# A change to a kernel

A Trainium2 kernel in raw Bass. Each change is traced through the code before it is run; then its result is given, and at the end why.

## The inputs

From the reference program:

~~~python
D_MODEL = 1024
BATCH = 1
SEQ = 1024
DEPTH = 1
MLSTM_HEADS = 4
MLSTM_HEAD_DIM = 256
MLSTM_WIDTH = MLSTM_HEADS * MLSTM_HEAD_DIM
MLSTM_CHUNK = 64
CONV_WIDTH = 4
ATTN_GROUPS = ((128, 1), (512, 4), (2048, 16))
N_GROUPS = len(ATTN_GROUPS)
HEADS_PER_GROUP = 4
ATTN_HEAD_DIM = 128
ATTN_HEADS = N_GROUPS * HEADS_PER_GROUP
ATTN_QKV_WIDTH = ATTN_HEADS * ATTN_HEAD_DIM
ATTN_OUT_WIDTH = HEADS_PER_GROUP * ATTN_HEAD_DIM
ROPE_DIM = ATTN_HEAD_DIM // 4
ROPE_THETA = 500000.0
EPS = 1e-6
IN_SPLITS = (MLSTM_WIDTH, MLSTM_WIDTH, MLSTM_WIDTH, MLSTM_WIDTH, MLSTM_HEADS, MLSTM_HEADS,
             ATTN_QKV_WIDTH, ATTN_QKV_WIDTH, ATTN_QKV_WIDTH, ATTN_OUT_WIDTH, D_MODEL, D_MODEL)
IN_WIDTH = sum(IN_SPLITS)
kernel_name = 'hybrid_mlstm_dilated_attn_block'
_drawn_inputs = setup_inputs
def setup_inputs(seed: int = 0) -> dict:
    key = jax.random.key(seed)
    ks = jax.random.split(key, 20)
    f32 = jnp.float32
    def nrm(k, shape, s):
        return jax.random.normal(k, shape, f32) * s
    x = nrm(ks[0], (BATCH, SEQ, D_MODEL), 1.0)
    c = nrm(ks[1], (BATCH, D_MODEL), 1.0)
    positions = (jax.random.randint(ks[2], (BATCH, 1), 0, 1024) + jnp.arange(SEQ)[None, :]).astype(jnp.int32)
    w_ada = nrm(ks[3], (DEPTH, D_MODEL, 3 * D_MODEL), D_MODEL ** -0.5)
    b_ada = nrm(ks[4], (DEPTH, 3 * D_MODEL), 0.02)
    g_norm = 1.0 + nrm(ks[5], (DEPTH, D_MODEL), 0.02)
    w_in = nrm(ks[6], (DEPTH, D_MODEL, IN_WIDTH), D_MODEL ** -0.5)
    b_igate = nrm(ks[7], (DEPTH, MLSTM_HEADS), 0.1)
    b_fgate = 3.0 + 3.0 * jax.random.uniform(ks[8], (DEPTH, MLSTM_HEADS), f32)
    w_conv = nrm(ks[9], (DEPTH, CONV_WIDTH, MLSTM_WIDTH), CONV_WIDTH ** -0.5)
    b_conv = nrm(ks[10], (DEPTH, MLSTM_WIDTH), 0.02)
    w_q_mlstm = nrm(ks[11], (DEPTH, MLSTM_HEADS, MLSTM_HEAD_DIM, MLSTM_HEAD_DIM), MLSTM_HEAD_DIM ** -0.5)
    w_k_mlstm = nrm(ks[12], (DEPTH, MLSTM_HEADS, MLSTM_HEAD_DIM, MLSTM_HEAD_DIM), MLSTM_HEAD_DIM ** -0.5)
    g_mlstm_head = 1.0 + nrm(ks[13], (DEPTH, MLSTM_HEADS, MLSTM_HEAD_DIM), 0.02)
    skip_mlstm = 1.0 + nrm(ks[14], (DEPTH, MLSTM_WIDTH), 0.02)
    w_out_mlstm = nrm(ks[15], (DEPTH, MLSTM_WIDTH, D_MODEL), MLSTM_WIDTH ** -0.5)
    w_out_attn = nrm(ks[16], (DEPTH, ATTN_OUT_WIDTH, D_MODEL), ATTN_OUT_WIDTH ** -0.5)
    w_out = nrm(ks[17], (DEPTH, D_MODEL, D_MODEL), D_MODEL ** -0.5)
    g_final = 1.0 + nrm(ks[18], (D_MODEL,), 0.02)
    return {'x': x, 'c': c, 'positions': positions, 'w_ada': w_ada, 'b_ada': b_ada,
            'g_norm': g_norm, 'w_in': w_in, 'b_igate': b_igate, 'b_fgate': b_fgate,
            'w_conv': w_conv, 'b_conv': b_conv, 'w_q_mlstm': w_q_mlstm, 'w_k_mlstm': w_k_mlstm,
            'g_mlstm_head': g_mlstm_head, 'skip_mlstm': skip_mlstm, 'w_out_mlstm': w_out_mlstm,
            'w_out_attn': w_out_attn, 'w_out': w_out, 'g_final': g_final}
def setup_inputs(seed=0):
    import zlib
    import numpy as np
    out = dict(_drawn_inputs(seed))
    spreads = {}
    factors = {'g_norm': 3.55,
     'b_igate': 64.0,
     'b_conv': 5.349,
     'g_mlstm_head': 64.0,
     'skip_mlstm': 24.437,
     'g_final': 8.685}
    for name, (base, spread) in spreads.items():
        noise = np.random.default_rng([zlib.crc32(name.encode()), seed]).standard_normal(out[name].shape)
        drawn = base * np.exp(spread * noise) if base else spread * noise
        out[name] = __import__('jax').numpy.asarray(drawn.astype(out[name].dtype))
    for name, factor in factors.items():
        out[name] = (out[name] * factor).astype(out[name].dtype)
    return out
~~~

## The kernel

This version passes the check below. Parts that the changes do not touch are left out, as marked.

~~~python
from contextlib import ExitStack
import numpy as np
import concourse.bass as bass
from concourse import mybir
F32, F32R, I32 = mybir.dt.float32, mybir.dt.float32r, mybir.dt.int32
ACT, ALU, AX = mybir.ActivationFunctionType, mybir.AluOpType, mybir.AxisListType
P = 128
D = 1024
S = 1024
KT = D // P
HALF = 512
HEADS, DH = 4, 256
NCH = S // P
# ... lines 14 to 39 left out
        self.eng, self.sem, self.n = eng, sem, 0
# ... lines 41 to 54 left out
def build(nc, a, out):
    with ExitStack() as top:
        def sem(name):
            return top.enter_context(nc.semaphore(name))
        def sb(name, shape, dt=F32, ctx=top):
            return ctx.enter_context(nc.sbuf_tensor(name, shape, dt))
        def dram(name, shape):
            return nc.dram_tensor(name, shape, F32, kind="Internal").ap()
        ps = top.enter_context(nc.psum_tensor("banks", [P, 8, HALF], F32))
        acc_d = dram("gate_products", [P, D])
# ... lines 65 to 74 left out
        with ExitStack() as ctx:
            w_sum = sb("w_sum", [P, HALF], F32, ctx)
        ident = sb("ident", [P, P])
# ... lines 78 to 87 left out
        with ExitStack() as ctx:
            raw_lo = sb("raw_lo", [P, KT, D], F32, ctx)
        h_lo = sb("h_lo", [P, KT, S], F32R)
        with ExitStack() as ctx:
            ring = buffers(sb, ctx, RING)
            with ExitStack() as inner:
                setting = buffers(sb, inner, SETTING)
# ... lines 95 to 104 left out
            with ExitStack() as inner:
                sums = {j: (sb(f"t{j}_hi", [P, KT // 2, HALF], F32R, inner), *split_in_place(sb, inner, f"t{j}_lo", [P, KT // 2, HALF]))
# ... lines 107 to 115 left out
        w_in, um_out = [[sem(f"{n}{b}") for b in range(2)] for n in ("w_in", "um_out")]
        kept = [sem("kept0"), sem("kept1")]
        tile_in = [sem(f"tile_in{k}") for k in range(KT + HEADS)]
        w_split, w_high, pool_s, proj = sem("w_split"), sem("w_high"), sem("pool_split"), sem("proj")
# ... lines 120 to 123 left out
        consts, t_raw, bw_split, dve_s, shared = sem("consts"), sem("t_raw"), sem("bw_split"), sem("dve_steps"), {}
        small_in, pos_in, g_ready, gate_read, x2_split, acc_out = (sem(n) for n in ("small_in", "pos_in", "g_ready", "gate_read", "x2_split", "acc_out"))
        def first_weights(sp, q):
            if q >= 2:
                sp.wait_ge(w_split, q + 1)
            sp.dma_start(ring["wraw"][:, q % 2, :], a["w_all"][q]).then_inc(w_in[q % 2], 16)
        stages = [setup(nc, a, sem, ps, locals()), mix(nc, a, sem, ps, locals()), merge(nc, a, sem, ps, locals()), finish(nc, a, out, sem, ps, locals())]
        block = top.enter_context(nc.Block())
        @block.sync
        def _(sp):
# ... lines 134 to 136 left out
        def _(pool):
# ... lines 138 to 140 left out
        def _(pe):
# ... lines 142 to 144 left out
        def _(act):
# ... lines 146 to 148 left out
        def _(dve):
            shared["step"] = Steps(dve, dve_s)
            for stage in stages:
                stage["vector"](dve)
def split_in_place(sb, ctx, name, shape):
    with ExitStack() as inner:
        raw = sb(name + "_raw", shape, F32, inner)
    return sb(name, shape, F32R, ctx), raw
def buffers(sb, ctx, table):
    return {name: sb(name, shape, dt, ctx) for name, shape, dt in table}
RING = [("wraw", [P, 2, D], F32), ("whi", [P, 2, D], F32R), ("wlo", [P, 2, D], F32R)]
SETTING = [
    ("s_wada", [P, NADA, D], F32),
    ("s_gw_raw", [P, KT, 64], F32), ("s_gw_hi", [P, KT, 64], F32R), ("s_gw_lo", [P, KT, 64], F32R),
# ... lines 163 to 169 stand in the diff
    ("qa", [P, 2, 2, S], F32),
    ("num1", [P, S], F32),
]
MIXING = [
    ("v1", [P, NCH, DH + 2], F32), ("og", [P, NCH, DH], F32),
    ("hc", [P, HEADS, 4, NCH], F32), ("gr", [P, P], F32), ("dec", [P, HEADS, NCH], F32),
    ("turn", [P, 2, 3 + S], F32),
    ("cv", [P, S], F32), ("sg", [P, S], F32), ("xc", [P, 2, S], F32),
    ("fold", [P, 2, 2, DH], F32R),
    ("sw", [P, 2, P], F32), ("kw", [P, 2, DH], F32), ("cst", [P, 2, DH + 1], F32),
    ("hin", [P, DH + 1], F32), ("hnb", [P, DH + 1], F32), ("small", [P, 4], F32), ("vr", [P, 6, NCH], F32),
    ("sm", [P, 2, 2, 2 * P], F32), ("pT", [P, 2, 2, P], F32), ("nm", [P, 2, 2], F32), ("acc", [P, D], F32), ("part", [P, HALF], F32),
# ... lines 182 to 187 left out
CLOSING = [("yg", [P, 2, D], F32), ("junk", [P, D], F32), ("row_stats", [P, 2, 7], F32)]
FINISHING = [
    ("m_hi", [P, 2, KT, P], F32R), ("m_lo", [P, 2, KT, P], F32R),
    ("gate", [P, D], F32), ("gf", [P, D], F32),
    ("bg", [P, D], F32), ("ones", [P, P], F32), ("x_rows", [P, 2, D], F32), ("y", [P, 2, D], F32),
]
def setup(nc, a, sem, ps, T):
    ident, zero, one, band, diag = T["ident"], T["zero"], T["one"], T["band"], T["diag"]
    h_hi, h_lo, x_raw = T["h_hi"], T["h_lo"], T["raw_lo"]
    m = T["mixing"]
    rc, gb, mprev, halfpi, cc = (m[n] for n in ("rc", "gb", "mprev", "halfpi", "cc"))
    starts = T["gating"]["g_starts"]
# ... lines 200 to 211 stand in the diff
    def sync(sp):
        sp.dma_start(crow[:, 0, :], a["c_row"].broadcast_to([P, D])).then_inc(c_in, 16)
        sp.dma_start(cc[:, 0, :], a["c_cols"]).then_inc(c_in, 16)
        T["first_weights"](sp, 0)
        for t in range(NCH):
# ... lines 217 to 224 stand in the diff
            sp.dma_start(wada[:, j % NADA, :], a["w_ada_cols"][j]).then_inc(ada_in[j % NADA], 16)
            if j in (6, 8):
                T["first_weights"](sp, j // 2 - 1)
    def gpsimd(pool):
        nc.gpsimd.memset(zero[:], 0.0).then_inc(setup_s, 1)
        nc.gpsimd.memset(ident[:], 0.0).then_inc(setup_s, 1)
        nc.gpsimd.memset(band[:], 0.0).then_inc(setup_s, 1)
        nc.gpsimd.memset(diag[:], 0.0).then_inc(setup_s, 1)
        nc.gpsimd.memset(halfpi[:], PI / 2).then_inc(setup_s, 1)
        nc.gpsimd.memset(starts[:], 1.0).then_inc(setup_s, 1)
        nc.gpsimd.memset(mprev[:], 0.0).then_inc(setup_s, 1)
        pool.wait_ge(setup_s, 7)
        nc.gpsimd.affine_select(out=ident[:], in_=ident[:], compare_op=ALU.not_equal, fill=1.0, base=0,
                                pattern=[[-1, P]], channel_multiplier=1).then_inc(consts, 1)
        nc.gpsimd.affine_select(out=band[:, 0:P], in_=band[:, 0:P], compare_op=ALU.is_ge, fill=NEG, base=0,
                                pattern=[[1, P]], channel_multiplier=-1).then_inc(consts, 1)
        nc.gpsimd.affine_select(out=band[:, P:], in_=band[:, P:], compare_op=ALU.is_ge, fill=NEG, base=0,
                                pattern=[[-1, P]], channel_multiplier=1).then_inc(consts, 1)
        nc.gpsimd.affine_select(out=diag[:], in_=diag[:], compare_op=ALU.is_ge, fill=NEG, base=0,
                                pattern=[[-1, P]], channel_multiplier=1).then_inc(consts, 1)
        nc.gpsimd.memset(starts[:, 0::P], 0.0).then_inc(consts, 1)
        nc.gpsimd.memset(one[:], 1.0).then_inc(consts, 1)
        pool.wait_ge(consts, 6)
        nc.gpsimd.memset(diag[64:128, 0:64], NEG).then_inc(consts, 1)
        pool.wait_ge(consts, 7)
        pool.sem_inc(w_split, 2)
        def weights(q):
            pool.wait_ge(w_in[q], 16)
            nc.gpsimd.tensor_tensor(whi[:, q, :], wraw[:, q, :], zero[:].broadcast_to([P, D]), ALU.add).then_inc(pool_s, 1)
# ... lines 254 to 261 stand in the diff
        nc.gpsimd.tensor_tensor(gw_lo[:], gw_raw[:], gw_hi[:].bitcast(F32), ALU.subtract).then_inc(gw_split, 1)
    def scalar(act):
        for b in range(2):
            act.sem_inc(T["kept"][b], 1)
        A = nc.scalar.activation
        act.dma_start(gn[:], a["g_cols"]).then_inc(small_in, 16)
        act.dma_start(bc[:], a["b_cols"]).then_inc(small_in, 16)
        act.dma_start(gb[:], a["gate_bias"]).then_inc(small_in, 16)
        act.dma_start(rc[:], a["rope_const"]).then_inc(small_in, 16)
        act.wait_ge(c_in, 32)
        A(crow[:, 1, :], crow[:, 0, :], ACT.Sigmoid).then_inc(c_sig, 1)
        A(cc[:, 1, :], cc[:, 0, :], ACT.Sigmoid).then_inc(c_sig, 1)
        def root(b):
            act.wait_ge(x_var, b + 1)
            A(xs[:, 2, 4 * b:4 * b + 4], xs[:, 1, 4 * b:4 * b + 4], ACT.Abs_reciprocal_sqrt).then_inc(x_root, 1)
        def square(t):
            act.wait_ge(tile_in[t], 16)
            if t > BY_ACT[0]:
                act.wait_ge(x_sq, t - BY_ACT[0])
            A(sq[:], x_raw[:, t, :], ACT.Square, accum_out=xs[:, 0, t:t + 1]).then_inc(x_sq, 1)
        def keep_turned(t):
            act.wait_ge(x_turned, t + 1)
            for h in range(2):
                A(xnT[:, 4 * h:4 * h + 4, t * P:(t + 1) * P], ps[:, turn_bank(t) + h, :].rearrange("p (k c) -> p k c", k=4),
                  ACT.Copy).then_inc(x_kept, 1)
        def high(k, part):
            act.wait_ge(ms_ready, k + 1)
            A(h_hi[:, k, part], xnT[:, k, part], ACT.Identity, scale=ms[:, 0, k:k + 1], bias=ms[:, 1, k:k + 1]).then_inc(h_high, 1)
        act.wait_ge(consts, 7)
        A(xs[:, 2, 7:8], one[:], ACT.Abs_reciprocal_sqrt).then_inc(c_sig, 1)
        act.wait_ge(c_sig, 3)
        act.dma_start(m["szb"][0:ROPE, :].bitcast(I32), a["positions"].partition_broadcast(ROPE)).then_inc(pos_in, 16)
        for t in BY_ACT:
            square(t)
            if t == NCH // 2 - 1:
                root(0)
# ... lines 298 to 308 stand in the diff
            A(xnT[:, k, :], xnT[:, k, :], ACT.Identity, scale=ms[:, 0, k:k + 1], bias=ms[:, 1, k:k + 1]).then_inc(h_full, 1)
        act.wait_ge(w_in[0], 32)
        A(x2_hi[:], wraw[:, 0, :], ACT.Copy).then_inc(x2_high, 1)
    def vector(dve):
        step = T["shared"]["step"]
        v = nc.vector
        for s, n in ((T["ua_done"], 1), (T["out_used"], 4), (T["masked"], 1)):
            dve.sem_inc(s, n)
# ... lines 317 to 323 stand in the diff
            v.tensor_scalar(var, xs[:, 0, part], 1.0 / D, EPS, ALU.mult, ALU.add).then_inc(x_var, 1)
            dve.wait_ge(x_root, b + 1)
            for out in (xs[:, 3, part], xs[:, 5, part]):
                step(v.scalar_tensor_tensor(w, r, -0.5, r, ALU.mult, ALU.mult))
                step(v.tensor_tensor(w, w, var, ALU.mult))
# ... lines 329 to 335 stand in the diff
                dve.wait_ge(ada_in[n % NADA], 16 * (n // NADA + 1))
                if n:
                    dve.wait_ge(ada_used, n)
                v.tensor_tensor_reduce(crow[:, 2, :], wada[:, n % NADA, :], crow[:, 1, :], 1.0,
                                       bc[:, (j - 1) * KT + k:(j - 1) * KT + k + 1], ALU.mult, ALU.add, ms[:, j, k:k + 1])\
                    .then_inc(ada_used, 1)
            dve.wait_ge(ada_used, 2 * k + 2)
            v.scalar_tensor_tensor(ms[:, 0, k:k + 1], ms[:, 2, k:k + 1], 1.0, gn[:, k:k + 1], ALU.add, ALU.mult).then_inc(ms_ready, 1)
# ... lines 344 to 355 stand in the diff
        for k in range(KT):
            if k + 1 < KT:
                modulation(k + 1)
            dve.wait_ge(h_full, k + 1)
            v.tensor_tensor(h_lo[:, k, :], xnT[:, k, :], h_hi[:, k, :].bitcast(F32), ALU.subtract).then_inc(h_low, 1)
        dve.wait_ge(x2_high, 1)
        v.tensor_tensor(x2_lo[:], wraw[:, 0, :], x2_hi[:].bitcast(F32), ALU.subtract).then_inc(x2_split, 1)
    def tensor(pe):
        t_ = nc.tensor
        def keep_busy(n):
            for _ in range(n):
                t_.transpose(ps[:, 0, 0:P], ident[:], ident[:])
        pe.sem_inc(proj, 4)
        pe.wait_ge(consts, 1)
        keep_busy(8)
        for t in range(NCH // 2):
            pe.wait_ge(tile_in[t], 16)
            keep_busy(8)
        for t in range(NCH):
            if t == NCH // 2:
# ... lines 376 to 387 stand in the diff
            parts = ((whi[:, 0, cols], wlo[:, 0, cols], ps[:, 0:2, :]), (whi[:, 1, cols], wlo[:, 1, cols], ps[:, 6:8, :]),
                     (gw_hi[:, k, :], gw_lo[:, k, :], ps[0:64, 4:6, :]))
            def by_high(j, h):
                w_hi, w_lo, to = parts[j]
                hi = h_hi[:, k, h * HALF:(h + 1) * HALF]
                t_.matmul(to[:, h, :], w_hi, hi, start=(k == 0), stop=False)
                t_.matmul(to[:, h, :], w_lo, hi, start=False, stop=False)
            if k == 0:
                pe.wait_ge(w_split, 3)
                pe.wait_ge(h_high, 1)
                by_high(0, 0)
                pe.wait_ge(h_high, 2)
                by_high(0, 1)
                pe.wait_ge(x_kept, 2 * NCH)
                for j in (1, 2):
                    pe.wait_ge(*((w_split, 4), (gw_split, 2))[j - 1])
# ... lines 404 to 411 left out
            for j, (w_hi, w_lo, to) in enumerate(parts):
                for h in range(2):
                    mm = t_.matmul(to[:, h, :], w_hi, h_lo[:, k, h * HALF:(h + 1) * HALF], start=False, stop=(k == KT - 1))
                    if k == KT - 1:
                        mm.then_inc(g_ready if j == 2 else proj, 1)
    return {"sync": sync, "gpsimd": gpsimd, "tensor": tensor, "scalar": scalar, "vector": vector}
def three_pass(t_, out, w_hi, w_lo, x_hi, x_lo, first, last):
    t_.matmul(out, w_hi, x_hi, start=first, stop=False)
    t_.matmul(out, w_hi, x_lo, start=False, stop=False)
    return t_.matmul(out, w_lo, x_hi, start=False, stop=last)
def mix(nc, a, sem, ps, T):
    ident, zero, band, diag, h_hi, h_lo = (T[n] for n in ("ident", "zero", "band", "diag", "h_hi", "h_lo"))
    rows_d, r1_d, wi_d, stat_d, coef_d, um_d, ua_d = (T[n] for n in ("rows_d", "r1_d", "wi_d", "stat_d", "coef_d", "um_d", "ua_d"))
    w_in, um_out, kept, w_split, pool_s, proj = (T[n] for n in ("w_in", "um_out", "kept", "w_split", "pool_s", "proj"))
    out_used, masked, p_kept, pv_kept, ua_done, ua_out = (T[n] for n in ("out_used", "masked", "p_kept", "pv_kept", "ua_done", "ua_out"))
    wraw, whi, wlo, qa, num1 = (T["kept_on"][n] for n in ("wraw", "whi", "wlo", "qa", "num1"))
    v1, og, hc, gr, dec, turn, cv, sg, xc, fold, sw, kw, cst, hin, hnb, small, vr, sm, pT, nm, acc, part, num0, ew, qm, vt, szb, st, ct, cw, \
        hpa, cosT, sinT, rc, gb, mprev, wlast, halfpi, cc = T["mixing"].values()
    rows, starts = (T["gating"][n] for n in ("g_rows", "g_starts"))
    x2_hi, x2_lo = T["setting"]["s_x2_hi"], T["setting"]["s_x2_lo"]
    small_in, pos_in, g_ready, gate_read, x2_split, acc_out = (T[n] for n in ("small_in", "pos_in", "g_ready", "gate_read", "x2_split", "acc_out"))
    rows_ready, consts, acc_d = T["rows_ready"], T["consts"], T["acc_d"]
    gate_parts, rows_out, rope_arg, rope_abs, acc_in, acc_used = \
        (sem(n) for n in ("gate_parts", "rows_out", "rope_arg", "rope_abs", "acc_in", "acc_used"))
    xc_hi, xc_lo = T["xc_hi"], T["xc_lo"]
    M0, M1, M2, A0, A1, A2 = (ps[:, b, :] for b in range(2, 8))
# ... lines 438 to 468 left out
    def sync(sp):
        def load(q):
            sp.wait_ge(w_split, q + 1)
            sp.dma_start(wraw[:, q % 2, :], a["w_all"][q]).then_inc(w_in[q % 2], 16)
# ... lines 473 to 481 left out
        def load_gate(j):
            if j:
                sp.wait_ge(acc_used, j)
            sp.dma_start(part[:], a["w_ada_gate"][j // 2 * P:(j // 2 + 1) * P, j % 2 * HALF:(j % 2 + 1) * HALF]).then_inc(acc_in, 16)
# ... lines 486 to 528 left out
    def gpsimd(pool):
        pool.wait_ge(x2_split, 1)
        pool.sem_inc(w_split, 1)
        for i in range(HEADS):
            for p in range(3 if i == 0 else 0, CHUNKS + (2 * FIRST if i == HEADS - 1 else 0)):
# ... lines 534 to 536 left out
                nc.gpsimd.tensor_tensor(wlo[:, hi, :], wraw[:, q % 2, :], whi[:, hi, :].bitcast(F32), ALU.subtract).then_inc(w_split, 1)
    def blocks(g, tile):
        return 2 if (g == 0 and tile > 0) or (g == 1 and tile % 2 == 1) else 1
    def tensor(pe):
        t_ = nc.tensor
        for i in range(0, HEADS):
            def project(n, h):
                pe.wait_ge(w_split, chunk(i, n) + 3)
                pe.wait_ge(kept[h], i * MAIN + n + 1)
                for k in range(KT):
                    mm = three_pass(t_, ps[:, h, :], whi[:, n % 2, k * P:(k + 1) * P], wlo[:, n % 2, k * P:(k + 1) * P],
                                    h_hi[:, k, h * HALF:(h + 1) * HALF], h_lo[:, k, h * HALF:(h + 1) * HALF],
                                    k == 0, k == KT - 1)
                mm.then_inc(proj, 1)
# ... lines 551 to 553 left out
            def project_tokens(n, h):
                pe.wait_ge(w_split, chunk(i, n) + 3)
                w_hi, w_lo = (x2_hi[:], x2_lo[:]) if (i, n) == (0, VA) else (whi[:, n % 2, :], wlo[:, n % 2, :])
# ... lines 557 to 570 left out
                for c in range(4 * h, 4 * h + 4):
                    to = ps[:, TOKEN_BANKS[n // 2 * 2][c // 2], (c % 2) * DH:(c % 2 + 1) * DH]
                    for j in range(KT // 2):
                        k = n % 2 * (KT // 2) + j
                        w = slice(j * DH, (j + 1) * DH)
                        mm = three_pass(t_, to, h_hi[:, k, c * P:(c + 1) * P], h_lo[:, k, c * P:(c + 1) * P],
                                        w_hi[:, w], w_lo[:, w], j == 0, j == KT // 2 - 1)
                mm.then_inc(proj, 1)
            def fold_weights():
                pe.wait_ge(w_split, fold_chunk(i) + 3)
                pe.wait_ge(p_kept, i * 12 + 1)
                pe.wait_ge(pv_kept, i * 12 + 1)
                w_hi, w_lo = (w[:, 0, :].rearrange("p (j e d) -> p j e d", j=2, e=2) for w in (whi, wlo))
                for d in range(2):
                    for e in range(2):
                        cols = slice(d * P, (d + 1) * P)
                        mm = three_pass(t_, A1[:, d * DH:(d + 1) * DH], w_hi[:, 0, e, cols], w_lo[:, 0, e, cols],
                                        w_hi[:, 1, e, :], w_lo[:, 1, e, :], e == 0, e == 1)
                mm.then_inc(proj, 2)
            def head_q():
# ... lines 591 to 594 left out
                for j in range(4):
                    pe.wait_ge(qk_kept, i * 4 + j + 1)
                    e, h = j // 2, j % 2
                    for d in range(2):
                        tok = slice(h * HALF, (h + 1) * HALF)
                        mm = three_pass(t_, (M0, M1)[h], fold[:, 0, d, e * P:(e + 1) * P], fold[:, 1, d, e * P:(e + 1) * P],
                                        xc_hi[:, d, tok], xc_lo[:, d, tok], d == 0, d == 1)
                    mm.then_inc(qk_out, 1)
            def scores_and_keys(c):
# ... lines 604 to 606 left out
                cs = slice(c * P, (c + 1) * P)
                for d in range(2):
                    t_.matmul(M0[:, 0:P], xc[:, d, cs], qm[:, d, cs], start=(d == 0), stop=(d == 1))
                for d in range(2):
                    mm = t_.transpose(M0[:, P + d * P:P + (d + 1) * P], xc[:, d, cs], ident[:])
                mm.then_inc(sk_out, 1)
            def numerator(c):
# ... lines 614 to 618 left out
                mm = t_.matmul(M1[:, 0:DH + 1], sw[:, c % 2, :], v1[:, c, 0:DH + 1], start=True, stop=True)
                for d in range(2) if c else ():
                    mm = t_.matmul(M2[:, 0:DH + 1], qm[:, d, c * P:(c + 1) * P], cst[:, d, :], start=(d == 0), stop=(d == 1))
                mm.then_inc(num_out, 1)
            def state_update(c):
                pe.wait_ge(num_kept, i * 8 + c + 2)
                for d in range(2):
                    mm = t_.matmul((M1, M2)[d][:, 0:DH + 1], kw[:, c % 2, d * P:(d + 1) * P], v1[:, c, 0:DH + 1],
                                   start=True, stop=True)
                mm.then_inc(upd_out, 1)
            def turn_output():
                pe.wait_ge(normed, i + 2)
                for j in range(4):
                    if j == 3:
                        pe.wait_ge(out_used, i * 4 + 5)
                    for c in range(4):
                        mm = t_.transpose((M0, M1, M2, M0)[j][:, c * P:(c + 1) * P],
                                          og[:, 4 * (j % 2) + c, (j // 2) * P:(j // 2 + 1) * P], ident[:])
                    mm.then_inc(out_turned, 1)
            def turn_values(g):
# ... lines 639 to 641 left out
                for j in range(2):
                    for c in range(4):
                        k = 4 * j + c
                        mm = t_.transpose((A1, A2)[j][:, c * P:(c + 1) * P], tn[g % 2][:, k * P:(k + 1) * P], ident[:])
                    mm.then_inc(v_turned, 1)
            def attend(g, x):
                if x == 0:
                    turn_values(g)
                if x < 4:
                    pe.wait_ge(roped, i * 6 + 2 * g + 2)
                    pe.wait_ge(masked, i * 24 + 8 * g + 2 * x + 1)
                    for u in range(2):
                        t, b = 2 * x + u, blocks(g, 2 * x + u)
                        mm = t_.matmul(A0[:, u * 2 * P:u * 2 * P + b * P], qa[:, g % 2, 0, t * P:(t + 1) * P],
                                       qa[:, g % 2, 1, (t + 1 - b) * P:(t + 1) * P], start=True, stop=True)
                    mm.then_inc(score_out, 1)
                if x >= 2:
# ... lines 659 to 661 left out
                    for u in range(2):
                        t, b = 2 * (x - 2) + u, blocks(g, 2 * (x - 2) + u)
                        for j in range(b):
                            mm = t_.matmul(A2[:, u * P:(u + 1) * P], vt[:, t + 1 - b + j, :], pT[:, u, j, :],
                                           start=(j == 0), stop=(j == b - 1))
                    mm.then_inc(pv_out, 1)
                if 1 <= x <= 4:
# ... lines 669 to 671 left out
                    for u in range(2):
                        for j in range(blocks(g, 2 * (x - 1) + u)):
                            mm = t_.transpose(A1[:, (2 * u + j) * P:(2 * u + j + 1) * P],
                                              sm[:, (x - 1) % 2, u, j * P:(j + 1) * P], ident[:])
                    mm.then_inc(p_turned, 1)
            for n in range(2 if i == 0 else 0, MAIN):
# ... lines 678 to 682 left out
                if n == 6 and i == 0:
                    pe.wait_ge(gr_in, 16)
                    t_.transpose(M2[:, 0:P], gr[:], ident[:]).then_inc(hc_turned, 1)
# ... lines 686 to 701 left out
    def scalar(act):
        A = nc.scalar.activation
        act.sem_inc(qk_kept, 2)
        act.sem_inc(pv_kept, 1)
        for i in range(0, HEADS):
            def keep(n, h):
                act.wait_ge(proj, product_done(i, n, h))
                src, fn = ps[:, h if (i, n) != (0, 1) else 6 + h, :], ACT.Copy
                tok = slice(h * HALF, (h + 1) * HALF)
# ... lines 711 to 716 left out
                elif n < QKV:
# ... lines 718 to 720 left out
                    src = ps[:, b:b + 2, :].rearrange("p b (c e) -> p (b c) e", e=DH)
                    dst = tn[h].rearrange("p (c e) -> p c e", e=DH) if n % 2 else (v1, og)[n // OA][:, 4 * h:4 * h + 4, 0:DH]
                elif n < ZA:
                    g, j = (n - QKV) // 3, (n - QKV) % 3
                    dst = stored(tn[g % 2] if j == 2 else qa[:, g % 2, j, :], g, h * HALF, HALF)
# ... lines 726 to 735 left out
            def weights_high(q, to, free):
                act.wait_ge(proj, free)
                act.wait_ge(w_in[q % 2], (q // 2 + 1) * 16)
                A(whi[:, to, :], wraw[:, q % 2, :], ACT.Copy).then_inc(w_high, 1)
# ... lines 740 to 745 left out
            def gate_rows():
                act.wait_ge(gate_read, 1)
                act.wait_ge(small_in, 64)
                A(rows[:, 2, :], ps[32:32 + HEADS, 4:6, :], ACT.Abs, bias=gb[32:32 + HEADS, 1:2]).then_inc(gate_parts, 1)
                A(rows[:, 0, :], ps[0:HEADS, 4:6, :], ACT.Identity, bias=gb[0:HEADS, 0:1]).then_inc(gate_parts, 1)
            def gate_logs():
                act.wait_ge(gate_parts, 2)
                A(rows[:, 2, :], rows[:, 2, :], ACT.Exp, scale=-1.0).then_inc(gate_parts, 1)
                act.wait_ge(gate_parts, 3)
                A(rows[:, 2, :], rows[:, 2, :], ACT.Ln, bias=1.0).then_inc(gate_parts, 1)
            def rope_tables():
                act.wait_ge(rope_arg, 1)
                act.wait_ge(consts, 7)
# ... lines 759 to 761 left out
                A(cosT[:], num1[0:ROPE, :], ACT.Sin, scale=-1.0, bias=halfpi[0:ROPE, :]).then_inc(rope_abs, 1)
# ... lines 763 to 777 left out
            def xc_high(q):
                act.wait_ge(xc_done, i * 2 + q + 1)
                A(xc_hi[:, q, :], xc[:, q, :], ACT.Copy).then_inc(xc_high_done, 1)
            def fold_high():
                act.wait_ge(proj, fold_done(i))
                A(fold[:, 0].rearrange("p d e -> p (d e)"), A1, ACT.Copy, scale=KSCALE).then_inc(fold_split, 1)
            def head_keep():
                act.wait_ge(ua_done, i + 1)
                for j in range(4):
                    e, h = j // 2, j % 2
                    act.wait_ge(qk_out, i * 4 + j + 1)
                    A(qm[:, e, h * HALF:(h + 1) * HALF], (M0, M1)[h], ACT.Copy).then_inc(qk_kept, 1)
            def head_decays():
                act.wait_ge(hc_turned, 1)
                turned = M2[:, 0:P].rearrange("p (h q c) -> p h q c", h=HEADS, q=4)
                A(hc[:, :, 0, :], turned[:, :, 0, :], ACT.Copy).then_inc(hc_done, 1)
# ... lines 794 to 802 left out
            def inter(c):
# ... lines 804 to 807 left out
                if c:
                    A(hin[:], M2[:, 0:DH + 1], ACT.Copy, scale=hc[:, i, 1, c:c + 1]).then_inc(inter_kept, 1)
# ... lines 810 to 814 left out
            def rstd():
# ... lines 816 to 818 left out
                A(vr[:, 3, :], vr[:, 2, :], ACT.Exp, scale=-0.5).then_inc(ln_done, 1)
            def attend(g, x):
                if x >= 2:
# ... lines 822 to 825 left out
                    A(num[g][:, 2 * P * s:2 * P * (s + 1)], A2[:, 0:2 * P], ACT.Copy).then_inc(pv_kept, 1)
# ... lines 827 to 897 left out
    def vector(dve):
# ... lines 899 to 902 left out
        v.tensor_scalar(row(3), ps[32:32 + HEADS, 4:6, :], gb[32:32 + HEADS, 1:2], 0.0, ALU.add, ALU.min).then_inc(gate_read, 1)
# ... lines 904 to 909 left out
        def gate_sums():
            dve.wait_ge(gate_read, 1)
            dve.wait_ge(gate_parts, 4)
            dve.wait_ge(consts, 7)
            step(v.tensor_tensor(row(3), row(3), row(2), ALU.subtract))
            step(v.tensor_tensor_scan(row(5), starts[:], row(3), 0.0, ALU.mult, ALU.add))
            step(v.tensor_tensor_scan(row(2), row(3), row(0), 0.0, ALU.add, ALU.max))
            step(v.tensor_tensor(row(4), row(5), row(2), ALU.subtract))
# ... lines 918 to 921 left out
            v.tensor_tensor(row(0), row(0), row(5), ALU.subtract).then_inc(rows_ready, 1)
# ... lines 923 to 925 left out
        def rope_angles():
# ... lines 927 to 931 left out
            step(v.tensor_scalar(kk, kk, 12582912.0, None, ALU.subtract))
# ... lines 933 to 938 left out
        def gate_part(j):
            k, to = j // 2, acc[:, j % 2 * HALF:(j % 2 + 1) * HALF]
# ... lines 941 to 947 left out
        for i in range(0, HEADS):
# ... lines 949 to 967 left out
            def xc_low(q):
                dve.wait_ge(xc_high_done, i * 2 + q + 1)
                v.tensor_tensor(xc_lo[:, q, :], xc[:, q, :], xc_hi[:, q, :].bitcast(F32), ALU.subtract).then_inc(xc_split, 1)
            def fold_low():
                dve.wait_ge(fold_split, i * 2 + 1)
                v.scalar_tensor_tensor(fold[:, 1].rearrange("p d e -> p (d e)"), A1, KSCALE,
                                       fold[:, 0].rearrange("p d e -> p (d e)").bitcast(F32), ALU.mult, ALU.subtract).then_inc(fold_split, 1)
# ... lines 975 to 1034 left out
            def head_scaled():
                for j in range(4):
                    q, h = j // 2, j % 2
                    dve.wait_ge(out_turned, i * 4 + j + 1)
                    part = xc[:, q, h * HALF:(h + 1) * HALF]
# ... lines 1040 to 1075 left out
            def weigh_groups():
# ... lines 1077 to 1081 left out
                v.tensor_tensor(ex, mx, top.unsqueeze(1).broadcast_to([P, GROUPS, NCH]), ALU.subtract).then_inc(ct_arg, 1)
# ... lines 1083 to 1152 left out
            if i == HEADS - 1:
                for q in range(2):
                    ks = slice(2 * q, 2 * q + 2)
                    t1 = T["sums"][1][2][:, ks, :]
                    step(v.tensor_tensor(t1, h_hi[:, ks, HALF:].bitcast(F32), h_hi[:, ks, 0:HALF].bitcast(F32), ALU.subtract))
                    step(v.tensor_tensor(t1, t1, h_lo[:, ks, HALF:].bitcast(F32), ALU.add))
                    v.tensor_tensor(t1, t1, h_lo[:, ks, 0:HALF].bitcast(F32), ALU.subtract).then_inc(T["t_raw"], 1)
# ... lines 1160 to 1188 left out
def merge(nc, a, sem, ps, T):
    h_hi, h_lo, um_d, ua_d, mg_d = (T[n] for n in ("h_hi", "h_lo", "um_d", "ua_d", "mg_d"))
    w_in, um_out, kept, tile_in, w_split, w_high, proj = (T[n] for n in ("w_in", "um_out", "kept", "tile_in", "w_split", "w_high", "proj"))
# ... lines 1192 to 1194 left out
    raw, whi, wlo, qa, mg = (T["kept_on"][n] for n in ("wraw", "whi", "wlo", "qa", "num1"))
# ... lines 1196 to 1224 left out
    def sync(sp):
        def load_pair(p):
            for c in range(2):
                if p == FIRST:
                    sp.wait_ge(w_split, SPLIT0 + 2 * FIRST - 1 + c)
                else:
                    sp.wait_ge(s_split, 1 + max(at_product(p - 1, j) for j in ((1, 2), (4, 5))[c]))
                sp.dma_start(raw[:, c, :], a["w_all"][Q0 + 2 * p + c]).then_inc(w_in[c], 16)
        def load_branch(r):
# ... lines 1234 to 1238 left out
            sp.dma_start(raw[:, at, 0:n], a["w_all"][Q0 + 2 * KT + r, :, 0:n]).then_inc(w_in[at], 16)
# ... lines 1240 to 1271 left out
    def gpsimd(pool):
# ... lines 1273 to 1275 left out
        def branch_low(r):
            n, to = width(r), (r + 1) % 2
            pool.wait_ge(bw_high, r + 1)
            nc.gpsimd.tensor_tensor(wlo[:, to, 0:n], raw[:, to, 0:n], whi[:, to, 0:n].bitcast(F32), sub).then_inc(bw_split, 1)
        for p in range(FIRST, KT):
            pool.wait_ge(w_in[1], 16 * (Q0 // 2 + p + 1))
            pool.wait_ge(w_in[0], 16 * (Q0 // 2 + p + 1))
# ... lines 1283 to 1317 left out
    def tensor(pe):
        t_ = nc.tensor
        def first_pairs(p, j, h):
            pe.wait_ge(w_split, SPLIT0 + 2 * p + j + 1)
# ... lines 1322 to 1331 left out
            for k in range(KT):
                mm = three_pass(t_, ps[:, 4 * p + 2 * j + h, :], whi[:, j, k * P:(k + 1) * P], wlo[:, j, k * P:(k + 1) * P],
                                h_hi[:, k, tok], h_lo[:, k, tok], k == 0, k == KT - 1)
            mm.then_inc(proj, 1)
# ... lines 1336 to 1345 left out
        def product(p, j):
# ... lines 1347 to 1354 left out
            for k in range(KH):
                cols = slice(k * P, (k + 1) * P)
                mm = three_pass(t_, to, whi4[:, at, cols], wlo4[:, at, cols], hi[:, k, :], lo[:, k, :],
                                k == 0, k == KH - 1)
            mm.then_inc(gprod, 1)
        def branch(r, m, k0, kn, banks):
# ... lines 1361 to 1365 left out
            for h in range(2):
# ... lines 1367 to 1369 left out
                for k in range(kn):
# ... lines 1371 to 1373 left out
                    mm = three_pass(t_, ps[:, banks[m % 2][h], :], whi[:, to, cols], wlo[:, to, cols],
                                    b_hi[k0 + k][:, tok], b_lo[k0 + k][:, tok], k == 0, k == kn - 1)
                mm.then_inc(proj, 1)
# ... lines 1377 to 1390 left out
    def scalar(act):
        A = nc.scalar.activation
        def first_sigmoid(p, j, h):
            act.wait_ge(proj, PROJ0 + 4 * p + 1 + 2 * (1 - h) + j)
            A(sig[p][:, j, h * HALF:(h + 1) * HALF], ps[:, 4 * p + 2 * j + h, :], ACT.Sigmoid).then_inc(sig_done, 1)
        def pair_high(j):
            act.wait_ge(proj, PROJ0 + 3 + j)
            act.wait_ge(w_in[j], 16 * (Q0 // 2 + 2))
            A(whi[:, j, :], raw[:, j, :], ACT.Copy).then_inc(w_high, 1)
        def sum_high(j, hi, raw_):
            for q in range(2):
                ks = slice(2 * q, 2 * q + 2)
                act.wait_ge(t_raw, 2 * turn_of[j] + q + 1)
                A(hi[:, ks, :], raw_[:, ks, :], ACT.Copy).then_inc(t_hi_done, 1)
        def weight_high(p, j):
# ... lines 1406 to 1411 left out
            if j in plain:
                act.wait_ge(w_in[j == 4], 16 * (Q0 // 2 + p + 1))
            else:
                act.wait_ge(s_added, made(p, j))
            A(whi4[:, weight_slot(o), :], source(p, j), ACT.Copy).then_inc(s_high, 1)
        def keep_first(p):
# ... lines 1418 to 1422 left out
            A(sig[p][:, 0, LEFT], bank(p, 1), ACT.Copy).then_inc(first_kept, 1)
# ... lines 1424 to 1428 left out
        def branch_high(r):
# ... lines 1430 to 1436 left out
            act.wait_ge(w_in[to], 16 * (Q0 // 2 + KT + r // 2 + 1))
            A(whi[:, to, 0:n], raw[:, to, 0:n], ACT.Copy).then_inc(bw_high, 1)
        def split_high(k):
# ... lines 1440 to 1446 left out
            A(b_hi[k], b_raw[k], ACT.Copy).then_inc(b_hi_done, 1)
        def out_high(k):
            act.wait_ge(tile_in[k], 48)
            A(wo[k][0], wo[k][2], ACT.Copy).then_inc(b_hi_done, 1)
# ... lines 1451 to 1507 left out
    def vector(dve):
# ... lines 1509 to 1549 left out
        def merge_tile(m):
# ... lines 1551 to 1554 left out
            for h in range(2):
# ... lines 1556 to 1562 left out
                v.tensor_tensor(sc, sc, ps[:, ua[h], :], ALU.mult).then_inc(merged_half, 1)
# ... lines 1564 to 1602 left out
def finish(nc, a, out, sem, ps, T):
# ... lines 1604 to 1616 left out
        (sem(n) for n in ("sq_done", "root_done", "varf_done", "scale_done", "weighed", "y_left", "y_right"))
    y_out = [sem("y_out0"), sem("y_out1")]
    BRANCH_DONE = branch_done(um_at(KT - 1), 1)
    def sync(sp):
# ... lines 1621 to 1625 left out
        sp.dma_start(bg[:], a["b_gate"].broadcast_to([P, D])).then_inc(row_in, 16)
        sp.dma_start(gf[:], a["g_final"].broadcast_to([P, D])).then_inc(row_in, 16)
        for t in range(0, NCH // 2):
            for b in range(2):
                rows = slice((t * 2 + b) * P, (t * 2 + b + 1) * P)
                sp.wait_ge(y_left, t * 2 + b + 1)
                sp.dma_start(out[rows, 0:HALF], y[:, b, 0:HALF]).then_inc(y_out[b], 16)
# ... lines 1633 to 1665 left out
    def tensor(pe):
        def gate_sum():
            pe.wait_ge(row_in, 48)
            pe.wait_ge(T["consts"], 8)
            for h in range(2):
                mm = nc.tensor.matmul(ps[:, 2 + h, :], ones[:], gate[:, h * HALF:(h + 1) * HALF], start=True, stop=True)
# ... lines 1672 to 1674 left out
        for t in range(0, NCH // 2):
            for b in range(2):
# ... lines 1677 to 1681 left out
                for h in range(2):
                    if (t, b, h) == (0, 0, 1):
                        gate_sum()
                    for k in range(KT):
# ... lines 1686 to 1690 left out
                        mm = three_pass(nc.tensor, ps[:, 2 * b + h, :], m_hi[:, b, k, :], m_lo[:, b, k, :], wo[k][0][:, cols],
# ... lines 1692 to 1694 left out
        A = nc.scalar.activation
# ... lines 1696 to 1745 left out
def kernel(**inputs):
# ... lines 1747 to 1749 left out
    w_in = x["w_in"][0]
# ... lines 1751 to 1812 left out
~~~

## The check

Each version is built for the chip and then run in the instruction-level simulator with its race detector on. The run must end, and the outputs must be finite and agree with the reference within bounds. A version can fail by a data race, a semaphore race, a deadlock, NaN or inf, wrong values, a read of memory that it has not written, or a refusal by the build. The simulator fills memory that was never written with NaN and refuses most reads of bytes that still belong to an earlier tile.

## Change 1, to the kernel above

~~~diff
--- before.py
+++ after.py
@@ -163,7 +163,7 @@
     ("s_gn", [P, KT], F32), ("s_bc", [P, 2 * KT], F32), ("s_ms", [P, 3, KT], F32), ("s_xs", [P, 6, KT], F32),
     ("s_apart", [P, 432], F32),
     ("s_x2_hi", [P, D], F32R), ("s_x2_lo", [P, D], F32R),
-    ("s_xnT", [P, KT, S], F32), ("s_crow", [P, 3, D], F32), ("s_sq", [P, D], F32), ("s_scale", [P, NCH, P], F32),
+    ("s_xnT", [P, KT, S], F32), ("s_crow", [P, 3, D], F32), ("s_sq", [P, D], F32),
 ]
 GATING = [("g_apart", [P, 17464], F32), ("g_rows", [HEADS, 6, S], F32), ("g_between", [P, 2136], F32), ("g_starts", [HEADS, S], F32)]
 STREAM = [
@@ -200,12 +200,12 @@
     wraw, whi, wlo = (T["ring"][n] for n in ("wraw", "whi", "wlo"))
     tile_in, w_in, w_split, pool_s, proj = (T[n] for n in ("tile_in", "w_in", "w_split", "pool_s", "proj"))
     small_in, pos_in, g_ready, x2_split = (T[n] for n in ("small_in", "pos_in", "g_ready", "x2_split"))
-    wada, gw_raw, gw_hi, gw_lo, gn, bc, ms, xs, _, x2_hi, x2_lo, xnT, crow, sq, scale = T["setting"].values()
+    wada, gw_raw, gw_hi, gw_lo, gn, bc, ms, xs, _, x2_hi, x2_lo, xnT, crow, sq = T["setting"].values()
     c_in, gw_in = sem("c_in"), sem("gw_in")
     ada_in = [sem(f"ada_in{j}") for j in range(NADA)]
     ada_used, gw_split, consts, setup_s = sem("ada_used"), sem("gw_split"), T["consts"], sem("pool_setup")
-    c_sig, c_silu, x_sq, x_var, x_root, x_scale, x_turned, x_kept = \
-        (sem(n) for n in ("c_sig", "c_silu", "x_sq", "x_var", "x_root", "x_scale", "x_turned", "x_kept"))
+    c_sig, c_silu, x_sq, x_var, x_root, x_norm, x_turned, x_kept = \
+        (sem(n) for n in ("c_sig", "c_silu", "x_sq", "x_var", "x_root", "x_norm", "x_turned", "x_kept"))
     ms_ready, h_full, h_high, h_low, x2_high = (sem(n) for n in ("ms_ready", "h_full", "h_high", "h_low", "x2_high"))
     def turn_bank(t):
         return 2 + 2 * (t % 3)
@@ -217,8 +217,8 @@
             sp.dma_start(x_raw[:, t, :], a["x"][t * P:(t + 1) * P, :]).then_inc(tile_in[t], 16)
         for j in range(2 * KT):
             if j == 2:
+                T["first_weights"](sp, 1)
                 sp.dma_start(gw_raw[:], a["w_gates"].rearrange("p (k c) -> p k c", k=KT)).then_inc(gw_in, 16)
-                T["first_weights"](sp, 1)
                 sp.dma_start(m["hpa"][:], a["head_params"]).then_inc(T["hp_in"], 16)
             if j >= NADA:
                 sp.wait_ge(ada_used, j - NADA + 1)
@@ -254,8 +254,9 @@
             pool.wait_ge(pool_s, q + 1)
             nc.gpsimd.tensor_tensor(wlo[:, q, :], wraw[:, q, :], whi[:, q, :].bitcast(F32), ALU.subtract).then_inc(w_split, 1)
         weights(0)
-        pool.wait_ge(x_scale, NCH)
-        weights(1)
+        pool.wait_ge(x_norm, NCH)
+        pool.wait_ge(pool_s, 2)
+        nc.gpsimd.tensor_tensor(wlo[:, 1, :], wraw[:, 1, :], whi[:, 1, :].bitcast(F32), ALU.subtract).then_inc(w_split, 1)
         pool.wait_ge(gw_in, 16)
         nc.gpsimd.tensor_tensor(gw_hi[:], gw_raw[:], zero[:].unsqueeze(2).broadcast_to([P, KT, 64]), ALU.add).then_inc(gw_split, 1)
         pool.wait_ge(gw_split, 1)
@@ -298,11 +299,13 @@
         for t in range(NCH):
             if t == NCH // 2 - 1:
                 root(1)
-            if t == NCH - 2:
-                act.wait_ge(x_kept, NCH)
-                high(0, slice(0, HALF))
+            if t == NCH // 2:
+                act.wait_ge(w_split, 3)
+                act.wait_ge(w_in[1], 16)
+                A(whi[:, 1, :], wraw[:, 1, :], ACT.Copy).then_inc(pool_s, 1)
             keep_turned(t)
         act.wait_ge(x_kept, 2 * NCH)
+        high(0, slice(0, HALF))
         for k in range(KT):
             high(k, slice(0, S) if k else slice(HALF, S))
             act.wait_ge(h_high, k + 2)
@@ -317,7 +320,7 @@
         dve.wait_ge(c_sig, 2)
         v.tensor_tensor(crow[:, 1, :], crow[:, 0, :], crow[:, 1, :], ALU.mult).then_inc(c_silu, 1)
         v.tensor_tensor(cc[:, 1, :], cc[:, 0, :], cc[:, 1, :], ALU.mult).then_inc(c_silu, 1)
-        def row_scales(b):
+        def normalise(b):
             part = slice(4 * b, 4 * b + 4)
             var, r, w = xs[:, 1, part], xs[:, 2, part], xs[:, 4, part]
             dve.wait_ge(x_sq, sum(t < 4 * b + 4 for t in BY_ACT))
@@ -329,7 +332,7 @@
                 step(v.scalar_tensor_tensor(out, w, 1.5, r, ALU.add, ALU.mult))
                 r = out
             for t in range(4 * b, 4 * b + 4):
-                v.tensor_scalar(scale[:, t, :], ident[:], xs[:, 5, t:t + 1], None, ALU.mult).then_inc(x_scale, 1)
+                v.tensor_scalar(x_raw[:, t, :], x_raw[:, t, :], xs[:, 5, t:t + 1], None, ALU.mult).then_inc(x_norm, 1)
         def modulation(k):
             for j in (2, 1):
                 n = 2 * k + 2 - j
@@ -344,12 +347,11 @@
         def square(t):
             dve.wait_ge(tile_in[t], 16)
             step(v.tensor_tensor_reduce(crow[:, 2, :], x_raw[:, t, :], x_raw[:, t, :], 1.0, 0.0, ALU.mult, ALU.add, xs[:, 0, t:t + 1]))
-        dve.wait_ge(consts, 1)
         for b in range(2):
             for t in BY_DVE:
                 if t // 4 == b:
                     square(t)
-            row_scales(b)
+            normalise(b)
         dve.wait_ge(c_silu, 2)
         dve.wait_ge(small_in, 64)
         modulation(0)
@@ -376,12 +378,12 @@
                 for late in range(NCH // 2, NCH):
                     pe.wait_ge(tile_in[late], 16)
                     keep_busy(4)
-            pe.wait_ge(x_scale, t + 1)
+            pe.wait_ge(x_norm, t + 1)
             if t >= 3:
                 pe.wait_ge(x_kept, 2 * t - 4)
             for d in range(KT):
-                mm = t_.matmul(ps[:, turn_bank(t) + d // 4, (d % 4) * P:(d % 4 + 1) * P], x_raw[:, t, d * P:(d + 1) * P], scale[:, t, :],
-                               start=True, stop=True)
+                mm = t_.transpose(ps[:, turn_bank(t) + d // 4, (d % 4) * P:(d % 4 + 1) * P], x_raw[:, t, d * P:(d + 1) * P],
+                                  ident[:])
             mm.then_inc(x_turned, 1)
         for k in range(KT):
             cols = slice(k * P, (k + 1) * P)
~~~

### Trace

1. The hunks, in order.
 - SETTING loses its last entry, `s_scale` (8 x 128 x 4 = 4096 bytes per partition).
 - The unpacking of `T["setting"].values()` loses `scale`. Semaphore `x_scale` becomes `x_norm`.
 - sync: at `j == 2` the load into `wraw[:, 1]` goes ahead of the `gw_raw` load.
 - gpsimd: `weights(1)` becomes waits on `x_norm` 8 and `pool_s` 2, then only the subtraction into `wlo[:, 1]`.
 - scalar: at t == 4 it waits `w_split` 3 and `w_in[1]` 16, copies `wraw[:, 1]` to `whi[:, 1]` and increments `pool_s`. `high(0, left)` moves from t == 6 to after the loop.
 - vector: `row_scales` becomes `normalise`, which scales `x_raw[:, t]` in place. The wait on `consts` 1 goes.
 - tensor: the matmul by a scaled diagonal becomes a transpose with `ident`, gated by `x_norm`.

2. Layout. Fifteen entries and fifteen names become fourteen and fourteen, and `_` still meets `s_apart`. `s_scale` was last, so no other SETTING buffer moves. GATING keeps its own pads: `g_starts` begins 69856 + 24576 + 8544 = 102976 bytes into its table. Most of the lines that nest the tables are left out; within the printed table only the tail shrinks. No new bytes are claimed.

3. Can the in-place write of `x_raw[:, t]` pass a reader of the raw tile? Readers are the squares. ACT runs `square(t)` for `BY_ACT`, each incrementing `x_sq`; `normalise(b)` waits `x_sq` at the number of ACT tiles below 4b+4. The in-code wait `x_sq, t - BY_ACT[0]` shows those tiles going in ascending, contiguous order, so at b = 0 every ACT tile below 4 is squared, and at b = 1 every one below 8. DVE's own squares are wrapped in `step`, before the `normalise` of their half. ACT may still square tile 4 or later while DVE writes tiles 0 to 3, which are disjoint. The read is finished before the write.

4. Has the tile landed in each case? DVE tiles wait `tile_in[t]` directly; ACT tiles waited it before the square that DVE waits for. The scalar `xs[:, 5, t]` comes from the second pass of the root loop, wrapped in `step`. The Trainium skill warns that a same-engine read after write needs a semaphore, and `step` is the device this code uses for it. Input and output of `tensor_scalar` are the identical access pattern, so the skill's warning about partial overlap in the two-port mode does not bite.

5. PE at t = 0 waits `x_norm` 1, at t = 4 waits 5, at t = 7 waits 8. DVE increments in tile order 0..7, so each count names its tile. `t_.transpose(out, x_raw[:, t, d*128...], ident)` gives [feature, token] in fp32, operands [128, 128], output 512 bytes inside a bank. The old product was x.T times diag(scale); scaling rows first, then transposing, is the same value. The tile's 8 outputs fill two banks at 2, 4 or 6, as before; reuse at t = 3 waits `x_kept` 2, meaning tile 0 was evacuated, and at t = 7 waits 10, meaning tiles 0 to 4.

6. `ident` without DVE's wait: DVE no longer reads it. PE waits `consts` 1 at the top, and further, `x_norm` follows `x_root`, which follows ACT's wait on `consts` 7. `gate_sums` keeps its own wait on 7. The removed wait takes nothing needed with it.

7. `pool_s` now has two incrementing engines. Could ACT's increment satisfy Pool's `wait_ge(pool_s, q + 1)` for q = 0? ACT first waits `w_split` 3. Pool brings `w_split` to 2 by `sem_inc`, and to 3 only by the subtraction that follows that very wait. So ACT's increment always comes second, taking `pool_s` from 1 to 2, and the wait on 2 needs both. The total stays 2, as before, for any later count.

8. Data of chunk 1. ACT reads `wraw[:, 1]` after `w_in[1]` 16. Pool no longer waits `w_in[1]` itself, but it waits `pool_s` 2, whose ACT increment follows that wait. `wlo[:, 1]` then raises `w_split` to 4; SP reloads `wraw[:, 1]` (q = 3) only after 4, so both reads are done and `w_in[1]` cannot reach 32 earlier. PE reads `whi[:, 1]` for part 1 after `w_split` 4, which follows ACT's copy. The copy writes F32R from F32 on ACT, SBUF to SBUF, a legal operand pair.

9. Does the new ACT wait close a cycle? It needs `w_split` 3, which asks Pool only for constants and `w_in[0]`. It needs `w_in[1]`, issued at j == 2 ahead of the wait under `if j >= NADA`. Even a one-slot ring would make j = 1 wait `ada_used` 1, which needs `modulation(0)` after `normalise(1)`, and that needs `root(1)`, issued by ACT at t == 3, ahead of the new wait. SP at j == 6 waits `w_split` 3, at j == 8 `w_split` 4; the latter needs `x_norm` 8, available from DVE after `root(1)`, and ACT's copy at t == 4. PE for tiles 0 to 3 does not wait on any of these. The chain runs forward.

10. `high(0, left)` later: `h_high` still reaches 1 with the left half and 2 with the right, before `wait_ge(h_high, 2)` and the in-place `xnT` rewrite. PE waits 1 and 2 in that order, by then on banks 0 and 1 only; banks 4 to 7 wait `x_kept` 16. `ms_ready` 1 comes from `modulation(0)`, which needs no PE product. No cycle arises.

11. `h_lo` reuses the bytes of `raw_lo`. DVE writes `h_lo` after `h_full`, after ACT's `x_kept` 16, after all PE transposes. The new DVE writers of `x_raw` are earlier on the same queue and followed by `x_norm`, which PE waited for. Ordered.

12. Nothing printed breaks. The riskiest access is the in-place normalisation against ACT's squares, closed by `dve.wait_ge(x_sq, sum(t < 4 * b + 4 for t in BY_ACT))`; next is the shared `pool_s`, closed by `act.wait_ge(w_split, 3)`. The forecast is that the version passes.

Verdict before the run: it passes the check (chance of passing: 90 in 100).

### Result

The version passed the check. It also gave the right result on a Trainium2 chip.

## Why change 1 passed

A near version failed with a semaphore race:

~~~text
SemaphoreRace: Activation (I-9249) increments semaphore 120:pool_split from 1 to 2 and is not ordered after Pool (I-557)'s wait for it >= 1, which can be met by Pool (I-555) (incremented it to 1) and also by this update: on hardware the wait may pass after either.
~~~

From that version to this one:

~~~diff
--- before.py
+++ after.py
@@ -301,4 +301,5 @@
                 root(1)
             if t == NCH // 2:
+                act.wait_ge(w_split, 3)
                 act.wait_ge(w_in[1], 16)
                 A(whi[:, 1, :], wraw[:, 1, :], ACT.Copy).then_inc(pool_s, 1)
~~~

The place most easily broken is `pool_s`, which this change gives a second incrementing engine. Pool's `weights(0)` increments it to 1 with the `whi[:, 0]` addition, waits `pool.wait_ge(pool_s, q + 1)` for 1, then subtracts and raises `w_split`. ACT's new copy into `whi[:, 1]` also increments `pool_s`.

ACT first passes `act.wait_ge(w_split, 3)`. Pool's `sem_inc(w_split, 2)` gives only 2; the third comes from the subtraction after Pool's wait for 1. So ACT's increment cannot help meet that wait, and the later `pool.wait_ge(pool_s, 2)` needs both increments.

The near version lacks that one wait. ACT then waits only `w_in[1]` there, a load that says nothing of Pool's progress on chunk 0. Its message says so: the Activation increment from 1 to 2 is not ordered after Pool's wait for >= 1, which Pool's own increment "and also" ACT's can meet. Had ACT's arrived first, Pool's wait could have passed before its own addition into `whi[:, 0]` had signalled completion; what the subtraction would then have read was not run.

The rule, drawn from the message: an increment that could meet another engine's wait in place of the intended one must be ordered after that wait or after the increments that the wait counts. The other main risk, scaling `x_raw` in place, is closed for ACT's squares by the `x_sq` wait.

The trace in hindsight. The forecast was right. Step 7 decided it: it asked whether ACT's increment could meet Pool's wait for 1 and closed that with `w_split` 3, the very line whose absence gives the near version's race. Step 9 showed that this wait closes no cycle, and the pass agrees. Step 3 rested on the unprinted `BY_ACT`, inferring its order from `x_sq, t - BY_ACT[0]`; step 4 relied on `step`, whose body is left out. The pass settles both doubts for the simulator, and the chip gave the right result.

To carry over. When one of two jobs that increment a shared semaphore moves to another engine, check that its increment is ordered after every wait for a lower count which it could otherwise meet, or after the increments which that wait counts.
